# A change to a kernel

A Trainium2 kernel in raw Bass. Each change is traced through the code before it is run; then its result is given, and at the end why.

## The inputs

From the reference program:

~~~python
D_MODEL = 1024
BATCH = 1
SEQ = 512
DEPTH = 2
DEC_BATCH = 8
DEC_SEQ = 1
PAST_LEN = 4096
PAGE_SIZE = 128
N_EVEN = (DEPTH + 1) // 2
N_ODD = DEPTH // 2
POOL_WINDOWS = (2, 4, 8, 16)
POOL_GROUPS = len(POOL_WINDOWS)
POOL_WIDTH = D_MODEL // 2
POOL_GW = POOL_WIDTH // POOL_GROUPS
POOL_BUF = max(POOL_WINDOWS) - 1
MLSTM_HEADS = 4
MLSTM_WIDTH = D_MODEL // 2
MLSTM_HEAD_DIM = MLSTM_WIDTH // MLSTM_HEADS
MLSTM_CHUNK = 128
MIX_WIDTH = POOL_WIDTH + MLSTM_WIDTH
IN_AB = POOL_WIDTH + 4 * MLSTM_WIDTH + 2 * MLSTM_HEADS
S5_GROUP_WIDTH = 16
S5_GROUPS = D_MODEL // S5_GROUP_WIDTH
S5_STATE = 64
S5_CHUNK = 128
S5_DT_MIN = 1e-3
S5_DT_MAX = 1e-1
MOE_GROUPS = 4
MOE_EXPERTS_PER_GROUP = 8
MOE_EXPERTS = MOE_GROUPS * MOE_EXPERTS_PER_GROUP
MOE_TOP_K = 2
MOE_HIDDEN = 256
RMS_EPS = 1e-6
kernel_name = 'hybrid_pool_mlstm_s5_hmoe_step'
~~~

The reference program's inputs, by name, type and shape:

~~~text
x_prompt: float32 [1, 512, 1024]
x_sample: float32 [8, 1, 1024]
state_pool: float32 [1, 8, 15, 512]
state_mlstm_c: float32 [1, 8, 4, 128, 128]
state_mlstm_n: float32 [1, 8, 4, 128]
state_mlstm_m: float32 [1, 8, 4]
state_s5_re: float32 [1, 8, 64, 64]
state_s5_im: float32 [1, 8, 64, 64]
norm_mix: float32 [2, 1024]
norm_ffn: float32 [2, 1024]
norm_final: float32 [1024]
w_in_ab: float32 [1, 1024, 2568]
b_gates: float32 [1, 8]
pool_w: float32 [1, 4, 128, 128]
pool_scale: float32 [1, 512]
w_out_ab: float32 [1, 1024, 1024]
s5_lam_re: float32 [1, 64, 64]
s5_lam_im: float32 [1, 64, 64]
s5_log_step: float32 [1, 64]
s5_b_re: float32 [1, 64, 64, 16]
s5_b_im: float32 [1, 64, 64, 16]
s5_c_re: float32 [1, 64, 16, 64]
s5_c_im: float32 [1, 64, 16, 64]
s5_d: float32 [1, 1024]
w_glu: float32 [1, 1024, 2048]
moe_w_group: float32 [2, 1024, 4]
moe_b_group: float32 [2, 4]
moe_w_expert: float32 [2, 1024, 32]
moe_b_expert: float32 [2, 32]
moe_w_gate: float32 [2, 32, 1024, 256]
moe_w_up: float32 [2, 32, 1024, 256]
moe_w_down: float32 [2, 32, 256, 1024]
~~~

## The kernel

This version passes the check below. Parts that the changes do not touch are left out, as marked.

~~~python
from contextlib import ExitStack
from math import pi
import numpy as np
import concourse.bass as bass
from concourse import mybir
F32 = mybir.dt.float32
I32 = mybir.dt.int32
ALU = mybir.AluOpType
ACT = mybir.ActivationFunctionType
AX = mybir.AxisListType.X
P = 128
D = 1024
# ... lines 13 to 22 left out
PAIRS = GU // 2
CW = 16
L = P // CW
NCH = SEQ // L
# ... lines 27 to 29 left out
E = 32
CAP = 64
ROUNDS = -(-NT // CAP)
EP = E // 2
# ... lines 34 to 37 left out
KQ = 4 * CW
KZERO = (L - 1) * KQ
KROW = 2 * (KZERO + L * KQ)
CONST = {}
_at = 0
for _name, _n in [("ident", P), ("before", P), ("ones", P), ("causal", P), ("window", 4 * NS),
                  ("iota", P), ("reve", E), ("revg", 4), ("tokid", 10),
                  ("row", 10), ("ramp", 4 * CW), ("head", 4 * P), ("last", P), ("diag", CW)]:
# ... lines 46 to 48 left out
def constants():
# ... lines 50 to 69 left out
    t = np.arange(CW)
# ... lines 71 to 77 left out
    put("diag", (p[:, None] % CW == t[None, :]).astype(np.float32))
# ... lines 79 to 142 left out
def bass_hybrid_step(nc, T):
    ctx = ExitStack()
    with ctx:
        sems = {}
        def sem(name):
            if name not in sems:
                sems[name] = ctx.enter_context(nc.semaphore(name))
            return sems[name]
        arena = ctx.enter_context(nc.sbuf_tensor("arena", [P, ARENA], F32))
        idx_list = ctx.enter_context(nc.sbuf_tensor("idx_list", [P, EP], I32))
        idx_dest = ctx.enter_context(nc.sbuf_tensor("idx_dest", [P, EP], I32))
# ... lines 154 to 157 left out
        def place(at, *shape, parts=P, base=0):
            n = int(np.prod(shape))
            assert at + n <= ARENA
            a = arena[base:base + parts, at:at + n]
            if len(shape) == 2:
                a = a.rearrange("p (a b) -> p a b", a=shape[0])
            if len(shape) == 3:
                a = a.rearrange("p (a b c) -> p a b c", a=shape[0], b=shape[1])
            if len(shape) == 4:
                a = a.rearrange("p (a b c d) -> p a b c d", a=shape[0], b=shape[1], c=shape[2])
            return a
# ... lines 169 to 171 left out
        def spread(a, n):
            a = a.unsqueeze(len(a.shape))
            return a.broadcast_to(tuple(a.shape[:-1]) + (n,))
        def spread_mid(a, n):
            a = a.unsqueeze(1)
            return a.broadcast_to((a.shape[0], n) + tuple(a.shape[2:]))
        ident, before, ones, causal = const("ident"), const("before"), const("ones"), const("causal")
# ... lines 179 to 213 left out
        WL = small(EP)
        empty = small(EP)
        A = STAGE_AT
# ... lines 217 to 247 left out
        TU = [place(A + 34128 + 528 * b, 528) for b in range(2)]
# ... lines 249 to 255 left out
        qs = place(A + 1536, H, P, parts=NS)
        DB = place(A + 41524, NS * H)
        WGU = [[[place(A + 4096 * b, KC, 512) for b in range(2)]],
               [[place(A + at + 4096 * b, KC, 512) for b in range(2)] for at in (8192, 24736, 32928)]]
        WGU[1][0][1], WGU[1][1][0] = (place(A + at, KC, 512) for at in (24736, 12288))
        WD = [[[place(A + 8192 + 2048 * b, 4, 512) for b in range(2)]],
              [[place(A + at + 2048 * b, 4, 512) for b in range(2)] for at in (0, 20480, 16384)]]
        XG = [[place(A + at + D * b, D) for b in range(2)] for at in (12288, 4096)]
        XT = [place(A + at, KC, P) for at in (14336, 6144)]
        SIL = [[place(A + 15360 + P * b, P) for b in range(2)], [place(A + at, P) for at in (42400, 41120)]]
        ACTB = [[place(A + at + P * b, P) for b in range(2)] for at in (15616, 41248)]
        AT = [[place(A + at + P * b, P) for b in range(2)] for at in (15872, 41504)]
        OHR = [[place(A + 17536 + P * q, P) for q in range(10)],
               [place(A + 41120 + P * q, P) for q in range(10)]]
        OHR_AGAIN = [[place(A + 16128 + P * q, P) for q in range(10)],
                     [place(A + 7168 + P * q, P) for q in range(8)] + ACTB[1]]
        PICK = [place(A + at, 5, P) for at in (16768, 41760)]
        HELD = [place(A + at, 5, P) for at in (16128, 7168)]
        HELD_TMP = [place(A + at, P) for at in (16768, 7808)]
        HELD_BY = [place(A + at, 2, 2) for at in (16896, 7936)]
        YE = [[place(A + 17408 + D * b, D) for b in range(2)], [GB, place(A + 7168, D)]]
        YL = [place(A + at, 2, 512) for at in (18432, 7168)]
        YG = [[[place(A + at, D) for at in (D * t, late)] for t, late in enumerate((5120, 6144, 7168, 17408, 14336))],
              [[place(A + at + D * j, D) for j in range(2)] for at in (12288, 14336, 28832, 30880)]]
        YG[1].append([place(A + at, D) for at in (20480, 22528)])
        HB = [[place(A + at, D) for at in (27904, 28928, 31040)], [place(A + 22592, D), place(A + 23616, D), GB]]
        HTB = [[place(at + 1024 * b, KC, P) for b in range(2)] for at in (A + 25824, A + 16384)]
        CIN = [place(A + 20224 + 512 * n, PAIRS, CW) for n in range(2)]
        VR = [place(at, 2, L, CW) for at in (A + 21248, A + 19456)]
        VI = [place(at, 2, L, CW) for at in (A + 21504, A + 19712)]
        TURNED = [place(A + 21696 + 2048 * half, 2, PAIRS // 2, NCH) for half in range(2)]
        TMP = place(A + 25824, PAIRS // 2, NCH)
        turn_ = [place(A + 26848 + 32 * n, PAIRS) for n in range(27)]
        PARAMS = place(A + 26848 + 32 * 27, 5 * PAIRS)
        param_ = [PARAMS[:, PAIRS * n:PAIRS * n + PAIRS] for n in range(5)]
        UNIT = [(turn_[12 + 2 * k], turn_[13 + 2 * k]) for k in range(6)]
        S5_AT = A + 21760
        BBR, BBI = place(S5_AT, PAIRS, CW), place(S5_AT + 512, PAIRS, CW)
# ... lines 294 to 299 stand in the diff
        BTMP = [place(A + 30016 + 512 * n, PAIRS, CW) for n in range(2)]
        M = place(A + 24736, PAIRS, 2, P)
        GR, GI = place(A + 32928, PAIRS, L + 1, CW), place(A + 37536, PAIRS, L + 1, CW)
        HC = place(A + 32928, 5, D)
        HX = place(A, GU, TILES, CW)
        HS = place(A + 4096, D)
        JUNK = [place(A + 5120, D), place(A + 38048, D)]
        PAD = place(A + 12288, GU, 2 * CW, parts=XSROWS)
        U = place(A + 5120, GU, UC)
        HR, HI = place(A, PAIRS, SC), place(A + 2304, PAIRS, SC)
        HALF_AT = [A + 10240, A + 24736]
        TS, TC = ([place(at + n, PAIRS // 2, NCH) for at in HALF_AT] for n in (0, 1024))
        RRI = [place(at + 2048, 2, PAIRS // 2, NCH) for at in HALF_AT]
        YK = [place(at, L, 512) for at in HALF_AT]
        TURNS = [place(at, 2 * PAIRS // 2 * NCH) for at in HALF_AT]
        TMQ = [place(at, 2, 4, NCH) for at in (A + 4608, A + 18432)]
        SZ = place(scratch_at + 256, 2, PAIRS, NS)
        BD = [place(A + 19456 + 1024 * n, PAIRS, 2 * CW) for n in range(2)]
        R8 = [place(A + 19456 + 1024 * half, PAIRS // 2, NCH) for half in range(2)]
        KS = place(S5_AT, 2, L, KQ)
        H0R, H0I = place(S5_AT + 1664, PAIRS * NS), place(S5_AT + 1920, PAIRS * NS)
        SHR, SHI = (place(S5_AT + 2176 + 256 * n, PAIRS, NS) for n in range(2))
        SHT = place(scratch_at, PAIRS, NS)
        SKIP = place(A + 21504, KC, CW)
        HEND = place(A + 23296, 2, PAIRS)
        TT = [place(at, 2 * 4, L * KQ) for at in (A + 14336, A + 28832)]
        YT = place(A + 18432, KC, NT)
        WGL_HALVES = [place(at, KC // 2, D) for at in (A + 14336, A + 28832)]
        WGL = place(A + 32928, KC, D)
        SIG = [place(A + 5120 + 512 * b, 512) for b in range(2)]
        GT = [place(A + 6144 + 512 * b, 512) for b in range(2)]
        SUM = place(A + 7168, 2, 512, parts=NS)
        def y_views(q, b):
            out = YK[q // 4][0:SC, :, (q % 4) * P:(q % 4 + 1) * P]
            return (out.rearrange("p l (j b c) -> p b j l c", b=2, c=CW)[:, b],
                    slot("y", q)[0:SC, b, :].rearrange("p (j l c) -> p j l c", j=4, l=L))
        hd, yd, kp = T["hd"], (T["yd0"], T["yd1"]), T["kp"]
        sdk, sdq, sdd = T["sdk"], T["sdq"], T["sdd"]
# ... lines 338 to 340 left out
        def taps(eng, s, half):
            rows = kp.rearrange("(j c) (n w) -> c n j w", c=CW, n=2)
            at = KZERO - KQ * s
            eng.dma_start(TT[half][CW * s:CW * s + CW], rows[:, half, :, at:at + L * KQ]
                          ).then_inc(sem(f"taps_in_{half}"), 16)
        def taps_of_group(pr, b):
            return TT[pr // 16][:, 2 * (pr % 4) + b].rearrange("p (l q c) -> p q l c", l=L, q=4)[:, pr % 16 // 4]
# ... lines 348 to 351 left out
        def first_slots(step, g, l, k):
# ... lines 353 to 355 left out
            scale = rstd[0:n, t:t + 1].unsqueeze(1).broadcast_to((n, 2, 2))
            step(g.tensor_tensor(by, ohp[0:n, t, :, 0:2], scale, ALU.mult))
            for j in range(2):
                hot = OHR[l][5 * j + t][0:n].rearrange("p (e s) -> p e s", e=2)
                out = (HELD[l][0:n, k], HELD_TMP[l][0:n])[j].rearrange("p (e s) -> p e s", e=2)
                step(g.tensor_tensor(out, hot, spread(by[:, j], CAP), ALU.mult))
            return g.tensor_tensor(HELD[l][0:n, k], HELD[l][0:n, k], HELD_TMP[l][0:n], ALU.add)
        def by_group(a):
            return a.rearrange("p (g c) -> p g c", c=CW)
# ... lines 365 to 397 left out
        def _(sp):
# ... lines 399 to 423 left out
            for n in range(10):
# ... lines 425 to 443 left out
                if n in (5, 7):
                    width = 2 * NT * D // P // 10
                    zeros = KZ.rearrange("p k n -> p (k n)")[:, 0:width].unsqueeze(1).broadcast_to((P, 10, width))
# ... lines 447 to 480 left out
            def load_gate_up(l, e, i, s):
                sp.dma_start(WGU[l][i][s], T["w_gu"][l][bass.ds(e, 1)].rearrange("e p k n -> p (e k) n")
                             ).then_inc(sem(f"wgu_in_{l}_{i}_{s}"), 16)
            def load_down(l, p, i, b):
                sp.dma_start(WD[l][i][b], T["w_down"][l][b][bass.ds(p, 1)].rearrange("j p k n -> p (j k) n")
                             ).then_inc(sem(f"wd_in_{l}_{i if l else b}"), 16)
            def experts(l):
                def turns(r):
# ... lines 489 to 496 left out
                    if not isinstance(r, int):
# ... lines 498 to 501 left out
                    if l == 0 or not isinstance(r, int):
# ... lines 503 to 507 left out
                    if l == 0:
                        with sp.Fori(0, EP - 1) as p:
                            pair(p, 0)
                    else:
                        with sp.Fori(0, 4) as k:
                            for i in range(3):
                                pair(3 * k + i, i)
                        pair(12, 0)
                turns(0)
                if l == 0:
                    sp.wait_ge(sem(f"gu_done_{l}"), E)
                    sp.wait_ge(sem(f"xt_done_{l}"), E + 4)
                sp.wait_ge(sem(f"y_out_{l}_1"), 112)
                sp.wait_ge(sem(f"y_out_{l}_0"), 128)
                for k, t in enumerate(combined_order(l)):
                    for j in range(2):
                        at = NT * j + P * t
                        load(YG[l][t][j][0:ROWS[t]], yd[l][at:at + ROWS[t]], f"tile_in_{t}")
                    if l and k == 0:
                        load(GB, T["norms"][4], "norm_in")
                sp.wait_ge(sem("most_ready"), l + 1)
                n = sp.value_load(most[0:1, l:l + 1], min_val=0, max_val=NT)
                with sp.If(n > CAP):
                    with sp.Fori(1, ROUNDS) as r:
                        with sp.If(n > r * CAP):
                            turns(r)
                    if l:
                        sp.wait_ge(sem(f"rounds_done_{l}"), 1)
                        load(GB, T["norms"][4], "norm_in")
                    sp.wait_ge(sem(f"rounds_done_{l}"), 14)
            sp.wait_ge(sem("x_mixed"), 1)
            for n in range(2):
                load(CIN[n], T["s5_cb"][n], "s5_in")
            experts(0)
            sp.wait_ge(sem("turns_out"), 48)
            sp.wait_ge(sem("down_done_0"), E)
            def load_turns(half):
                load(TURNS[half], T["turns"].rearrange("p (h n) -> h p n", h=2)[half], f"turns_in_{half}")
# ... lines 546 to 551 stand in the diff
            sp.dma_start(kv[:, :, KZERO:KROW // 2], KS.rearrange("p n l w -> p n (l w)")).then_inc(sem("taps_out"), 16)
            sp.wait_ge(sem("taps_out"), 16)
            sp.wait_ge(sem("h_2"), 5)
            for s in range(L // 2):
                taps(sp, s, 0)
            ring.wait_full(sp, "zs", 1)
            load_turns(1)
            for s in range(L // 2, L):
                taps(sp, s, 0)
            ring.wait_full(sp, "zs", 7)
            for s in range(L // 2):
                taps(sp, s, 1)
            sp.wait_ge(sem("ends_ready"), 4)
            sp.dma_start(T["s5_p"], HEND).then_inc(sem("stored"), 16)
            sp.dma_start(T["s5_sr"], SHR).then_inc(sem("stored"), 16)
            sp.dma_start(T["s5_si"], SHI).then_inc(sem("stored"), 16)
            ring.wait_full(sp, "y", 3)
            load(WGL_HALVES[0], T["w_glu"][0][:, 0:4], "w_in_0")
            ring.wait_full(sp, "y", 7)
            load(WGL_HALVES[1], T["w_glu"][0][:, 4:8], "w_in_1")
            load(WGL, T["w_glu"][1], "w_out_in")
            ring.wait_full(sp, "yT", KC - 1)
            for s in range(2):
                load_gate_up(1, s, 0, s)
            for b in range(2):
                load_down(1, 0, 0, b)
            ring.wait_full(sp, "gl", 0, TILES)
            for s in range(2):
                load_gate_up(1, 2 + s, 1, s)
            sp.wait_ge(sem("routed"), routed(1, "main", 4))
            for s in range(2):
                load_gate_up(1, 4 + s, 2, s)
            sp.wait_ge(sem("routed"), routed(1, "lg", 4))
            for b in range(2):
                load_down(1, 2, 2, b)
            sp.wait_ge(sem("h_out"), 160)
            for b in range(2):
                load_down(1, 1, 1, b)
# ... lines 590 to 598 left out
        def _(pe):
# ... lines 600 to 607 left out
            pe.sem_inc(sem("m_turned"), 2)
# ... lines 609 to 742 left out
            def router(l, x, tokens_of, w, w_ready):
                emitted = [0]
                def done(mm, *job):
# ... lines 746 to 750 left out
                def main(k, *between):
# ... lines 752 to 757 left out
                    if i == TILES:
                        if l == 0:
                            pe.wait_ge(sem("mlstm_parts"), 4)
                        done(sample_product(o, x, lambda kc: w[:, kc]), "main", k)
# ... lines 762 to 772 left out
                    done(mm, "main", k)
                def transpose(k):
# ... lines 775 to 785 left out
                    done(mm, "tr", k)
                def logits(k):
# ... lines 788 to 797 left out
                    done(mm, "lg", k)
                def position(k):
# ... lines 800 to 808 left out
                    if k != 1:
                        done(mm, "pos", k)
# ... lines 811 to 852 left out
                done(pe.matmul(total_slot(l), ones, both, start=True, stop=True), "total", 0)
# ... lines 854 to 865 left out
            def experts(l):
                def turns(r):
                    if not isinstance(r, int):
# ... lines 869 to 874 left out
                    if isinstance(r, int):
# ... lines 876 to 878 left out
                    pe.sem_inc(sem("marks"), 1)
# ... lines 880 to 885 left out
                    def loads(i):
                        return -(-(EP - i) // SLOTS[l])
# ... lines 888 to 900 left out
                    def pair(p, half, i, lap, follows=True):
# ... lines 902 to 911 left out
                        if isinstance(r, int) and not follows:
# ... lines 913 to 921 left out
                        if l == 0 and isinstance(r, int):
                            pe.wait_ge(sem("v_ready"), p + 1)
                            pe.wait_ge(sem("m_copied"), p + 1)
                            for j in range(2):
                                for ri in range(2):
                                    mm = pe.transpose(ps[:, 4 + j, P * (1 + ri):P * (2 + ri)],
                                                      (VR, VI)[ri][half][:, j].rearrange("p l c -> p (l c)"),
                                                      ident)
                            mm.then_inc(sem("m_turned"), 1)
                    if not isinstance(r, int):
                        for s in range(2):
                            tokens(0, 0, s)
                    if l == 0:
                        with pe.Fori(0, EP // 2 - 1) as k:
                            for half in range(2):
                                pair(2 * k + half, half, 0, 2 * k + half)
                        if isinstance(r, int):
                            pe.wait_ge(sem("most_ready"), l + 1)
                            most_rows = pe.value_load(most[0:1, l:l + 1], min_val=0, max_val=NT)
                        pair(EP - 2, 0, 0, EP - 2)
                        pair(EP - 1, 1, 0, EP - 1, follows=False)
                    else:
# ... lines 944 to 946 left out
                        if isinstance(r, int):
                            pe.wait_ge(sem("most_ready"), l + 1)
                            most_rows = pe.value_load(most[0:1, l:l + 1], min_val=0, max_val=NT)
                        for p in range(12, EP):
                            pair(p, p % 2, p % 3, p // 3, follows=p < EP - 1)
                    if isinstance(r, int):
# ... lines 953 to 1005 left out
            def tap_products(n):
                ring.wait_free(pe, "k", n)
                o = slot("k", n)[:, 0, :]
                for pb in range(4):
                    for pq in range(4):
                        pr = 16 * n + 4 * pb + pq
                        out = o[32 * pq:32 * pq + 32, pb * P:(pb + 1) * P]
                        pe.matmul(out, BD[0][:, pr], GR[:, pr, 0:L], start=True, stop=False)
                        mm = pe.matmul(out, BD[1][:, pr], GI[:, pr, 0:L], start=False, stop=True)
# ... lines 1015 to 1052 left out
            def from_states(pr):
                for h_, g_ in ((HR, GR), (HI, GI)):
                    for b, out in enumerate(outs_of(pr)):
                        half = slice(64 * b, 64 * b + 64)
                        mm = pe.matmul(out, h_[half, pr], g_[half, pr, 1:L + 1], start=False, stop=h_ is HI,
# ... lines 1058 to 1064 left out
            def turned(kc):
# ... lines 1066 to 1068 left out
                transposes(("yT", kc), [(o[:, l // 4, (l % 4) * SC:(l % 4 + 1) * SC],
                                         YK[kc // 4][0:SC, l, at:at + P]) for l in range(L)])
# ... lines 1071 to 1081 left out
            pe.wait_ge(sem("taps_in_0"), 16 * L)
# ... lines 1083 to 1094 left out
            pe.wait_ge(sem("taps_in_1"), 16 * L)
# ... lines 1096 to 1154 left out
        def cmul(tt, outr, outi, ar_, ai_, br_, bi_, x1, x2, sign=1):
            tt(x1, ai_, bi_, ALU.mult)
            tt(outr, ar_, br_, ALU.mult)
            tt(outr, outr, x1, ALU.subtract if sign > 0 else ALU.add)
            tt(x2, ar_, bi_, ALU.mult)
            tt(outi, ai_, br_, ALU.mult)
            tt(outi, outi, x2, ALU.add if sign > 0 else ALU.subtract)
        mag8, lbr, lbi, qr_, qi_, t1, t2 = sp_[:7]
        par_mag8, par_lbr, par_lbi, par_qr, par_qi = param_
        def phases(tt, half, m):
            def unit(a):
                return spread(a[:, PAIRS // 2 * half:PAIRS // 2 * (half + 1)], m)
# ... lines 1167 to 1173 left out
        def _(act):
# ... lines 1175 to 1210 left out
            for n in range(4):
# ... lines 1212 to 1215 left out
                for b in range(2):
                    step(a.copy(in_time(UE[:, n, CW:CW + SEQ], b),
                                src[:, b, 0:2 * P].rearrange("p (i m) -> p i m", i=2)))
                give(act, a.copy(us[:, n], src[:, 1, 2 * P:2 * P + NS]), "z", n)
                if n == 0:
                    act.wait_ge(sem("s5_by_pool"), 1)
                    step(a.activation(par_mag8, turn_a, ACT.Exp, scale=float(L)))
# ... lines 1223 to 1256 left out
            def make_bd(q, step):
                act.wait_ge(sem("s5_by_pool"), 2)
                step(a.copy(BD[q], before[:, 0:1].unsqueeze(1).broadcast_to((P, PAIRS, 2 * CW))))
                for g2 in range(2):
                    ins = a.copy(BD[q][64 * g2:64 * g2 + 64, :, CW * g2:CW * g2 + CW],
                                 (BBR, BBI)[q][64 * g2:64 * g2 + 64])
# ... lines 1263 to 1265 left out
            def clear_pad(step):
                step(a.copy(PAD.rearrange("p g c -> p (g c)"),
                            before[0:XSROWS, 0:1].broadcast_to((XSROWS, 2 * D))))
            def fill_pad(step):
                rows_ = by_group(HS[0:NS])
                step(a.copy(PAD[0:NS, :, CW:2 * CW], rows_))
                a.copy(PAD[XSROWS - NS:XSROWS, :, 0:CW], rows_).then_inc(sem("pad_ready"), 1)
# ... lines 1273 to 1317 left out
                    step(a.activation(warm, ident[:, 0:1], ACT.Sqrt))
                look_at(4)
                tile_root(act, n, ORDER[4], 4)
                normal(4)
                act.wait_ge(sem("softmax_args"), l + 1)
                step(a.activation(gexp, gexp, ACT.Exp))
                a.activation(dexp, dexp, ACT.Exp).then_inc(sem("softmax_exps"), 1)
                for b in range(2):
                    act.wait_ge(sem("first_rows"), 2 * l + b + 1)
                    a.copy(XG[l][0][:, 512 * b:512 * b + 512], main_slot(l, 0)[:, b, :]).then_inc(sem("first_copied"), 1)
            def experts(l):
                def turns(r):
                    if isinstance(r, int):
                        step(a.activation(warm, ident[:, 0:1], ACT.Silu))
                    act.sem_inc(sem("marks"), 1)
                    def pair(p, last=False):
                        n = 2 * p + E * r
                        for s in range(2):
                            act.wait_ge(sem(f"gu_done_{l}"), n + s + 1)
                            act.wait_ge(sem(f"act_ready_{l}"), n + 2)
                            a.activation(SIL[l][s], ps[:, 2 + s, 0:P], ACT.Silu).then_inc(sem(f"silu_{l}"), 1)
                        if last:
                            act.wait_ge(sem("picks_by_pe"), 6 * l + 1)
                            step(a.copy(PICK[l][:, 0:4].rearrange("p t n -> p (t n)"), ps[:, 0, :]))
                            a.copy(PICK[l][:, 4], pick_slot(4)).then_inc(sem("picks_by_act"), 1)
                            act.wait_ge(sem(f"y_out_{l}_1"), 112)
                            act.wait_ge(sem(f"down_done_{l}"), E)
                            a.activation(YL[l][:, 1], ps[:, 7, :], ACT.Copy, scale=WL[:, EP - 1:EP]
                                         ).then_inc(sem("picks_by_act"), 1)
                    with act.Fori(0, EP - 1) as p:
                        pair(p)
                    if isinstance(r, int):
                        act.wait_ge(sem("most_ready"), l + 1)
                        most_rows = act.value_load(most[0:1, l:l + 1], min_val=0, max_val=NT)
                    pair(EP - 1, isinstance(r, int))
                    act.sem_inc(sem("marks"), 1)
                    if isinstance(r, int):
                        return most_rows
# ... lines 1356 to 1361 stand in the diff
                        make_bd(q, step)
                    clear_pad(step)
                for k, t in enumerate(combined_order(l)):
                    act.wait_ge(sem(f"combined_{l}"), k + 1)
                    tile_squares(act, 2 * l + 2, t, JUNK[l], k)
                    tile_root(act, 2 * l + 2, t, k)
                if l == 0:
                    act.wait_ge(sem("h_2"), 4)
                    fill_pad(step)
                with act.If(n > CAP):
                    with act.Fori(1, ROUNDS) as r:
                        with act.If(n > r * CAP):
                            turns(r)
                    act.wait_ge(sem(f"rounds_done_{l}"), 1)
                    for t in range(5):
                        a.activation(JUNK[l], X[:, t, :], ACT.Square, accum_out=ss[:, t:t + 1]
                                     ).then_inc(sem(f"rounds_done_{l}"), 1)
                        act.wait_ge(sem(f"rounds_done_{l}"), t + 2)
                    act.wait_ge(sem(f"rounds_done_{l}"), 7)
                    a.activation(root, var, ACT.Sqrt).then_inc(sem(f"rounds_done_{l}"), 1)
                    act.wait_ge(sem(f"rounds_done_{l}"), 14)
                    if l == 0:
                        done = [14]
                        def again(ins):
                            done[0] += 1
                            ins.then_inc(sem(f"rounds_done_{l}"), 1)
                            act.wait_ge(sem(f"rounds_done_{l}"), done[0])
                        clear_pad(again)
                        fill_pad(again)
            router(0, lambda k: None)
            experts(0)
            def taps_of(n):
                take(act, "k", n)
                give(act, a.copy(KS[:, n].rearrange("p l (q c) -> p q l c", q=4),
                                 slot("k", n)[:, 0, :].rearrange("p (q l c) -> p q l c", q=4, l=L)), "k", n)
            for n in range(2):
                taps_of(n)
            zeros = before[:, 0:1]
            def decays(half):
                step(a.copy(R8[half], spread(mag8[:, PAIRS // 2 * half:PAIRS // 2 * (half + 1)], NCH)))
                a.copy(R8[half][:, :, 0:1], zeros.unsqueeze(1).broadcast_to((P, PAIRS // 2, 1))
# ... lines 1403 to 1422 left out
            for s in range(L // 2, L):
# ... lines 1424 to 1465 left out
        def _(dve):
# ... lines 1467 to 1496 left out
            step(v.memset(UE[:, :, 0:CW], 0.0))
# ... lines 1498 to 1506 left out
            for l in range(2):
                tt(WR[l], WR[l], spread(GK[:, l], 36), ALU.mult)
# ... lines 1509 to 1522 left out
            stt(lf, lf, 0.0, tr_, ALU.min, ALU.subtract)
# ... lines 1524 to 1526 left out
            tt(ar[:, 0:SEQ], li[:, 0:SEQ], bc_[:, 0:SEQ], ALU.subtract)
# ... lines 1528 to 1534 left out
            stt(er[:, 0:SEQ], bc_[:, 0:SEQ], -1.0, mr[:, 0:SEQ], ALU.mult, ALU.subtract)
# ... lines 1536 to 1539 left out
            for g_ in range(4):
                w = 2.0 ** -(g_ + 1)
                tt(sos[:, g_], slot_flat("ws")[:, g_ * NS:(g_ + 1) * NS], us[:, g_], ALU.add)
                ins = v.scalar_tensor_tensor(DT[:, g_, SEQ:NT], sos[:, g_], w, us[:, g_], ALU.mult, ALU.subtract)
# ... lines 1544 to 1555 left out
            tt(SM[:, 4:8], SG[:, 0:4], SG[:, 4:8], ALU.subtract)
            tt(SM[:, 8:12], SM[:, 4:8], m0s, ALU.max)
            tt(SM[:, 0:4], m0s, SM[:, 8:12], ALU.subtract)
            tt(SM[:, 4:8], SM[:, 4:8], SM[:, 8:12], ALU.subtract)
# ... lines 1560 to 1581 left out
            for c in range(TILES):
# ... lines 1583 to 1604 left out
                if c == 0:
                    dve.wait_ge(sem("gate_exps"), 3)
                    tt(ks, ks, spread(SM[:, 4:8], P), ALU.mult)
                    tt(n0s, n0s, spread(SM[:, 0:4], P), ALU.mult)
# ... lines 1609 to 1616 left out
            tt(qs, sq, spread(sden[:, 4:8], P), ALU.mult)
# ... lines 1618 to 1660 left out
            def choose(l, k):
# ... lines 1662 to 1673 left out
                tt(me[0:n].rearrange("p (g k) -> p g k", g=4), el.rearrange("p (g k) -> p g k", g=4),
                   spread(gneg[0:n], 8), ALU.add)
# ... lines 1676 to 1687 left out
                tt(ids[0:n, t], ohp[0:n, t], spread(tokid, E), ALU.mult)
# ... lines 1689 to 1718 left out
            tt(CS, CS, spread(DB, P), ALU.mult)
            kb4 = KB.rearrange("p (n h) k -> p n h k", h=H)
            tt(kb4, kb4, spread(vs.rearrange("p h n -> p n h"), P), ALU.mult)
# ... lines 1722 to 1730 left out
            def router(l, produce):
# ... lines 1732 to 1760 left out
                tt(gexp, LG[:, :, 0:4], spread(gmax, 4), ALU.subtract)
                tt(dexp, m2, m1, ALU.subtract)
# ... lines 1763 to 1773 left out
                for j in range(2):
                    tt(ohw[:, :, j], ohp[:, :, j], spread(pw_[:, j], E), ALU.mult)
# ... lines 1776 to 1790 left out
            def tokens_out(l, n, b):
                dve.wait_ge(sem(f"xt_done_{l}"), n + b + 5)
                v.tensor_tensor(XT[l][:, 4 * b:4 * b + 4], ps[:, b, :].rearrange("p (k t) -> p k t", k=4),
                                spread(GK[:, l, 4 * b:4 * b + 4], P), ALU.mult).then_inc(sem(f"xt_ready_{l}"), 1)
# ... lines 1795 to 1797 left out
            def rows_of_lists(l, src, step):
                held, second = hit[:, 0, 0:EP], hit[:, 1, 0:EP]
                of_pairs(held, src, step)
                step(v.tensor_scalar(empty, held, 0.0, 65536.0, ALU.is_equal, ALU.mult))
                step(v.tensor_scalar(second, held, NT + 0.5, -float(NT), ALU.is_gt, ALU.mult))
                step(v.scalar_tensor_tensor(held, held, -1.0, empty, ALU.add, ALU.add))
                step(v.tensor_tensor(idx_list[:, :], held, second, ALU.add))
                return held, second
            def experts(l):
                def lists_again(r):
                    n = 26
                    def lstep(ins, k):
                        ins.then_inc(sem(f"list_steps_{l}"), 1)
                        dve.wait_ge(sem(f"list_steps_{l}"), n * r + k - n)
                    at = [17]
                    def nstep(ins):
                        at[0] += 1
                        lstep(ins, at[0])
                    for q in range(10):
                        v.tensor_scalar(OHR_AGAIN[l][q], const("iota"), RK.rearrange("p j t -> p (j t)")[:, q:q + 1],
                                        None, ALU.is_equal).then_inc(sem(f"list_steps_{l}"), 1)
                    dve.wait_ge(sem(f"list_steps_{l}"), n * r + 10 - n)
                    dve.sem_inc(sem(f"lists_{l}"), 1)
                    lstep(v.tensor_scalar(QR, RK, 0.0, None, ALU.is_ge), 11)
                    lstep(v.scalar_tensor_tensor(QR, RK, float(CAP), QR, ALU.is_lt, ALU.mult), 12)
                    lstep(v.tensor_scalar(CC, QR, -65536.0, 65536.0, ALU.mult, ALU.add), 13)
                    lstep(v.tensor_tensor(idx_back[:, :], const("row"), CC.rearrange("p j t -> p (j t)"), ALU.add), 14)
                    lstep(v.tensor_tensor(CC, CC, EID, ALU.add), 15)
                    lstep(v.tensor_tensor(CC, CC, RK, ALU.add), 16)
                    lstep(v.tensor_scalar(RK, RK, -float(CAP), None, ALU.add), 17)
                    dve.wait_ge(sem(f"list_done_{l}"), 2 * r + 1)
                    held, _ = rows_of_lists(l, ps[:, 0, 0:E], nstep)
                    dve.sem_inc(sem(f"lists_{l}"), 1)
                    nstep(v.tensor_copy(idx_dest[:, :], held))
                    dve.wait_ge(sem(f"list_done_{l}"), 2 * r + 2)
                    nstep(v.tensor_copy(WL[0:CAP], ps[0:CAP, 1, 0:E:2]))
                    nstep(v.tensor_copy(WL[CAP:P], ps[CAP:P, 1, 1:E:2]))
                    assert at[0] == n
                    dve.sem_inc(sem(f"lists_{l}"), 1)
# ... lines 1837 to 1844 stand in the diff
                                            ).then_inc(sem(f"act_ready_{l}"), 1)
                        for s in range(2):
                            dve.wait_ge(sem(f"at_done_{l}"), n + s + 1)
                            v.tensor_copy(AT[l][s], ps[:, 4 + s, 0:P]).then_inc(sem(f"at_ready_{l}"), 1)
                        if follows:
                            for b in range(2):
                                tokens_out(l, n + 2, b)
                        if last:
                            dve.wait_ge(sem(f"y_out_{l}_1"), 112)
                            dve.wait_ge(sem(f"down_done_{l}"), E - 1)
                            v.tensor_scalar(YL[l][:, 0], ps[:, 6, :], WL[:, EP - 1:EP], None, ALU.mult
                                            ).then_inc(sem(f"y_ready_{l}"), 2)
                        else:
                            if not (isinstance(k, int) and isinstance(r, int) and k + r == 0):
                                gone = 16 * k + 128 * r
                                if half and not isinstance(r, int):
                                    gone = gone - 16
                                dve.wait_ge(sem(f"y_out_{l}_{half}"), gone)
                            w = WL[:, bass.ds(p, 1)].broadcast_to((P, 512))
                            for b in range(2):
                                dve.wait_ge(sem(f"down_done_{l}"), n + b + 1)
                                v.tensor_tensor(YE[l][half][:, 512 * b:512 * b + 512], ps[:, 6 + b, :], w, ALU.mult
                                                ).then_inc(sem(f"y_ready_{l}"), 1)
                        if l == 0 and isinstance(r, int):
                            dve.wait_ge(sem("m_turned"), p + 3)
                            v.tensor_copy(M[:, bass.ds(2 * p, 2)].rearrange("p j r n -> p j (r n)"),
                                          ps[:, 4:6, P:3 * P]).then_inc(sem("m_copied"), 1)
                    if not isinstance(r, int):
                        for s in range(2):
                            tokens_out(l, E * r, s)
                    if isinstance(r, int):
                        ts(QR, RK, float(CAP), None, ALU.is_lt)
                        ts(CC, QR, -65536.0, 65536.0, ALU.mult, ALU.add)
                        tt(CC, CC, EID, ALU.add)
                        tt(CC, CC, RK, ALU.add)
                        for t in range(5):
                            ts(PICK[l][:, t], const("last"), CC[:, 0, t:t + 1], None, ALU.is_equal)
                            stt(PICK[l][:, t], const("last"), CC[:, 1, t:t + 1], PICK[l][:, t], ALU.is_equal, ALU.add)
# ... lines 1883 to 1889 left out
                    if isinstance(r, int):
# ... lines 1891 to 1893 left out
                    pair(E // 2 - 1, E // 4 - 1, 1, False, isinstance(r, int))
                    if isinstance(r, int):
# ... lines 1896 to 1934 left out
                    else:
                        dve.wait_ge(sem(f"more_in_{l}"), 160 * r)
                        dve.sem_inc(sem("marks"), 1)
# ... lines 1938 to 1992 left out
            def states(half, first, count):
                prs = slice(PAIRS // 2 * half + first, PAIRS // 2 * half + first + count)
                x, y, tc, ts_ = (a_[:, first:first + count] for a_ in (RRI[half][:, 0], RRI[half][:, 1],
# ... lines 1996 to 2001 left out
                tt(hr[:, :, 1:NCH], hr[:, :, 1:NCH], y[:, :, 0:n], ALU.subtract)
# ... lines 2003 to 2061 left out
        def _(pool):
# ... lines 2063 to 2090 left out
            pool.sem_inc(sem("s5_by_pool"), 1)
# ... lines 2092 to 2121 left out
            ring.wait_full(pool, "ws")
            for g in range(4):
                src = UE[:, g]
                for q in range(g + 1):
                    d = 2 ** q
                    dst = TU[q % 2]
                    step(g_.tensor_tensor(dst[:, 2 * d - 1:528], src[:, 2 * d - 1:528], src[:, d - 1:528 - d], ALU.add))
                    src = dst
                other = TU[(g + 1) % 2]
                step(g_.tensor_scalar(other[:, CW:528], src[:, CW:528], 2.0 ** -(g + 1), None, ALU.mult))
                ramp = const("ramp")[:, CW * g:CW * g + CW]
                step(g_.tensor_tensor(other[:, CW:2 * CW], src[:, CW:2 * CW], ramp, ALU.mult))
                step(g_.tensor_tensor(DT[:, g, 0:SEQ], other[:, CW:528], UE[:, g, CW:528], ALU.subtract))
                if g == 0:
                    pool.wait_ge(sem("early_parts"), 2)
                pool.sem_inc(sem("pool_mixed"), 1)
            pool.wait_ge(sem("s5_in"), 64)
            cmul(tt, BBR, BBI, spread(qr_, CW), spread(qi_, CW), BIN[0], BIN[1], BTMP[0], BTMP[1])
            step(g_.memset(PWR[:, :, 0], 1.0))
            step(g_.memset(PWI[:, :, 0], 0.0))
            for j in range(1, L + 1):
                cmul(tt, PWR[:, :, j], PWI[:, :, j], PWR[:, :, j - 1], PWI[:, :, j - 1], lbr, lbi, t1, t2)
            for j in range(L):
                step(g_.tensor_copy(BACKR[:, :, j], PWR[:, :, L - 1 - j]))
                step(g_.tensor_copy(BACKI[:, :, j], PWI[:, :, L - 1 - j]))
            pool.sem_inc(sem("s5_by_pool"), 1)
            def experts(l):
                pool.wait_ge(sem("x_tile"), 10 * l + 5)
                for k in range(4):
                    pool.wait_ge(sem("ranked"), 5 * l + k + 1)
                    first_slots(step, g_, l, k).then_inc(sem("first_held"), 1)
                    pool.wait_ge(sem("first_held"), 5 * l + k + 1)
                pool.wait_ge(sem("kz_out"), 48)
                pool.wait_ge(sem("h_out"), 80 * l + 80)
                def matrices(p, half, t):
                    done = [0]
                    def mul_add(out, a, b, c, d, op, tmp):
# ... lines 2159 to 2165 stand in the diff
                        return a[:, two].unsqueeze(2).broadcast_to((P, 2, n, CW))
                    pr_, pi_ = spread(PWR[:, two], CW), spread(PWI[:, two], CW)
# ... lines 2168 to 2180 stand in the diff
                    def gather(p, half):
                        t = p + 16 * r
                        now = idx_now[:, half:half + 1]
                        pool.wait_ge(sem(f"xt_done_{l}"), 2 * t + 2)
                        pool.sem_inc(sem("marks"), 1)
                        g_.tensor_copy(now, idx_list[:, bass.ds(p, 1)]).then_inc(sem(f"idx_{l}"), 1)
                        pool.wait_ge(sem(f"idx_{l}"), t)
                        pool.sem_inc(sem("marks"), 1)
                        g_.indirect_dma_start(out=XG[l][half], out_offset=None, in_=hd,
                                              in_offset=bass.IndirectOffsetOnAxis(ap=now, axis=0),
                                              bounds_check=NT - 1, oob_is_err=False
                                              ).then_inc(sem(f"xg_in_{l}_{half}"), 16)
                    def scatter(p, half):
                        now = idx_now[:, 2 + half:3 + half]
                        pool.wait_ge(sem(f"y_ready_{l}"), 2 * p + E * r + 4)
                        pool.sem_inc(sem("marks"), 1)
                        g_.tensor_copy(now, idx_dest[:, bass.ds(p, 1)]).then_inc(sem(f"idx_dest_{l}"), 1)
                        pool.wait_ge(sem(f"idx_dest_{l}"), p + EP * r + (1 if isinstance(r, int) else 0))
                        pool.sem_inc(sem("marks"), 1)
                        g_.indirect_dma_start(out=yd[l], out_offset=bass.IndirectOffsetOnAxis(ap=now, axis=0),
                                              in_=YE[l][half], in_offset=None,
                                              bounds_check=2 * NT - 1, oob_is_err=False
                                              ).then_inc(sem(f"y_out_{l}_{half}"), 16)
                    def build(p, half):
                        if l == 0 and isinstance(r, int):
                            matrices(p, half, p)
                    if not isinstance(r, int):
                        gather(0, 0)
                    gather(1, 1)
                    gather(2, 0)
                    pool.wait_ge(sem(f"lists_{l}"), 3 * r + 3)
                    pool.sem_inc(sem("marks"), 1)
                    if l == 0 and isinstance(r, int):
                        pool.wait_ge(sem("stored"), 16 * 7)
                        pool.wait_ge(sem("s5_in"), 96)
                        step(g_.tensor_scalar(CIN[1], CIN[1], -1.0, None, ALU.mult))
                    build(0, 0)
                    if isinstance(r, int):
                        pool.wait_ge(sem("most_ready"), l + 1)
                        most_rows = pool.value_load(most[0:1, l:l + 1], min_val=0, max_val=NT)
                    with pool.Fori(0, EP // 2 - 2) as k:
# ... lines 2222 to 2225 left out
                    scatter(EP - 4, 0)
                    gather(EP - 1, 1)
                    build(EP - 3, 1)
                    scatter(EP - 3, 1)
                    build(EP - 2, 0)
                    scatter(EP - 2, 0)
                    build(EP - 1, 1)
                    if not isinstance(r, int):
                        scatter(EP - 1, 1)
                        for s in range(2):
                            pool.wait_ge(sem(f"y_out_{l}_{s}"), 128 * r + 128 - 16 * s)
                        pool.sem_inc(sem("marks"), 1)
                        for j in range(2):
                            if j:
                                pool.wait_ge(sem(f"more_in_{l}"), 160 * r - 80)
                                pool.sem_inc(sem("marks"), 1)
                            for t in range(5):
                                m = ROWS[t]
                                g_.indirect_dma_start(out=X[0:m, t], out_offset=None, in_=yd[l],
                                                      in_offset=bass.IndirectOffsetOnAxis(
# ... lines 2246 to 2248 left out
                    if isinstance(r, int):
# ... lines 2250 to 2261 left out
            tt(SKIP, spread_mid(const("diag"), KC), spread(DSK, CW), ALU.mult)
            def add_turned(q):
# ... lines 2264 to 2266 left out
                tt(out[:, 1], out[:, 1], tmp[:, 0], ALU.subtract)
# ... lines 2268 to 2274 left out
            def last_states(half):
                prs = slice(PAIRS // 2 * half, PAIRS // 2 * (half + 1))
                x, y, tc, ts_ = (a_[:, :, NCH - 1] for a_ in (RRI[half][:, 0], RRI[half][:, 1], TC[half], TS[half]))
                part = SHT[:, 0:PAIRS // 2, 0]
                pool.wait_ge(sem("scanned"), half + 1)
                for end, a_, b_, op in ((HEND[:, 0, prs], x, y, ALU.subtract), (HEND[:, 1, prs], y, x, ALU.add)):
                    tt(end, a_, tc, ALU.mult)
# ... lines 2282 to 2284 left out
            pool.wait_ge(sem("s5_in"), 128)
            for o, x, y, op in ((SHR, H0R, H0I, ALU.subtract), (SHI, H0I, H0R, ALU.add)):
                x, y = (z.rearrange("p (r n) -> p r n", n=NS) for z in (x, y))
                tt(o, x, spread(lbr, NS), ALU.mult)
                tt(SHT, y, spread(lbi, NS), ALU.mult)
# ... lines 2290 to 2314 left out
def kernel(**inputs):
# ... lines 2316 to 2320 left out
    def rep(a):
        return np.broadcast_to(a, (P,) + a.shape)
# ... lines 2323 to 2331 left out
    down = n["moe_w_down"].reshape(2, EP, 4, P, 2, 512).transpose(0, 4, 1, 3, 2, 5)
    glu = n["w_glu"][0]
    arrays = dict(
# ... lines 2335 to 2348 left out
        s5_ls=groups(np.broadcast_to(n["s5_log_step"][0][:, None], (GU, 64))),
# ... lines 2350 to 2378 left out
~~~

## The check

Each version is built for the chip and then run in the instruction-level simulator with its race detector on. The run must end, and the outputs must be finite and agree with the reference within bounds. A version can fail by a data race, a semaphore race, a deadlock, NaN or inf, wrong values, a read of memory that it has not written, or a refusal by the build. The simulator fills memory that was never written with NaN and refuses most reads of bytes that still belong to an earlier tile. The race detector takes semaphore waits and drains, with what follows from them, as order. Queue order serves between TensorE's matmuls and transposes, except in the row-tile case below; on another engine it does not order a compute instruction's write after an earlier compute instruction's read, whatever the distance. It also counts as data races, when nothing orders them, two engines on one PSUM bank and 32-partition quadrant, reads included; two matmuls from different row tiles of one tiling mode into one bank and quadrant; and two Pool instructions in which different Q7 cores both read or both write the same 16 partitions, the cores being counted from each operand's start partition. A wait on an engine's compute instruction covers its earlier compute instructions. Most reads of SBUF or PSUM bytes last written under another tensor's name are refused, padding included.

## Change 1, to the kernel above

~~~diff
--- before.py
+++ after.py
@@ -294,6 +294,7 @@
         sp_ = [place(S5_AT + 1024 + 32 * n, PAIRS) for n in range(20)]
         PWR, PWI = place(S5_AT + 1664, PAIRS, L + 1), place(S5_AT + 1952, PAIRS, L + 1)
         GTMP = place(S5_AT + 2240, 2, L + 1, CW)
+        VTMP = place(A + 42144, 2, L, CW)
         BACKR, BACKI = place(S5_AT + 1024 + 320, PAIRS, L), place(S5_AT + 2528, PAIRS, L)
         DSK = place(S5_AT + 2952, KC)
         BIN = [place(A + 24736 + 512 * n, PAIRS, CW) for n in range(2)]
@@ -546,6 +547,7 @@
             load_turns(0)
             sp.wait_ge(sem("kz_out"), 48)
             sp.wait_ge(sem("v_ready"), EP)
+            sp.wait_ge(sem("g_ready"), EP)
             load(H0R, T["s5_h0r"], "s5_in")
             load(H0I, T["s5_h0i"], "s5_in")
             sp.wait_ge(sem("taps_ready"), 1)
@@ -1356,6 +1358,7 @@
                 n = turns(0)
                 step(a.activation(warm, ident[:, 0:1], ACT.Sqrt))
                 if l == 0:
+                    act.wait_ge(sem("g_ready"), EP)
                     act.wait_ge(sem("v_ready"), EP)
                     act.wait_ge(sem("m_turned"), EP + 2)
                     for q in range(2):
@@ -1837,8 +1840,24 @@
                 def turns(r):
                     if not isinstance(r, int):
                         lists_again(r)
+                    def inputs_of(p, half):
+                        two = bass.ds(2 * p, 2)
+                        br_, bi_ = (a_[:, two].unsqueeze(2).broadcast_to((P, 2, L, CW)) for a_ in (BBR, BBI))
+                        pr_, pi_ = spread(BACKR[:, two], CW), spread(BACKI[:, two], CW)
+                        dve.wait_ge(sem("s5_by_pool"), 2)
+                        dve.wait_ge(sem("m_turned"), p + 1)
+                        done = 0
+                        for out, other, op in ((VR[half], (br_, bi_), ALU.subtract), (VI[half], (bi_, br_), ALU.add)):
+                            for o, x, y, f in ((out, pr_, other[0], ALU.mult), (VTMP, pi_, other[1], ALU.mult),
+                                               (out, out, VTMP, op)):
+                                done += 1
+                                v.tensor_tensor(o, x, y, f).then_inc(sem("v_steps"), 1)
+                                dve.wait_ge(sem("v_steps"), 6 * p + done)
+                        dve.sem_inc(sem("v_ready"), 1)
                     def pair(p, k, half, follows, last=False):
                         n = 2 * p + E * r
+                        if l == 0 and isinstance(r, int):
+                            inputs_of(p, half)
                         for s in range(2):
                             dve.wait_ge(sem(f"silu_{l}"), n + s + 1)
                             v.tensor_tensor(ACTB[l][s], SIL[l][s], ps[:, 2 + s, P:2 * P], ALU.mult
@@ -2159,7 +2178,7 @@
                         for o, x, y, f in ((out, a, b, ALU.mult), (tmp, c, d, ALU.mult), (out, out, tmp, op)):
                             done[0] += 1
                             g_.tensor_tensor(o, x, y, f).then_inc(sem("matrix_steps"), 1)
-                            pool.wait_ge(sem("matrix_steps"), 12 * t + done[0])
+                            pool.wait_ge(sem("matrix_steps"), 6 * t + done[0])
                             pool.sem_inc(sem("marks"), 1)
                     two = bass.ds(2 * p, 2)
                     def by_step(a, n):
@@ -2168,13 +2187,7 @@
                     cr_, nci = by_step(CIN[0], L + 1), by_step(CIN[1], L + 1)
                     mul_add(GR[:, two], pr_, cr_, pi_, nci, ALU.add, GTMP)
                     mul_add(GI[:, two], pr_, nci, pi_, cr_, ALU.subtract, GTMP)
-                    pr_, pi_ = spread(BACKR[:, two], CW), spread(BACKI[:, two], CW)
-                    br_, bi_ = by_step(BBR, L), by_step(BBI, L)
-                    pool.wait_ge(sem("m_turned"), t + 1)
-                    pool.sem_inc(sem("marks"), 1)
-                    mul_add(VR[half], pr_, br_, pi_, bi_, ALU.subtract, GTMP[:, :, 0:L])
-                    mul_add(VI[half], pr_, bi_, pi_, br_, ALU.add, GTMP[:, :, 0:L])
-                    pool.sem_inc(sem("v_ready"), 1)
+                    pool.sem_inc(sem("g_ready"), 1)
                 def turns(r):
                     pool.wait_ge(sem(f"lists_{l}"), 3 * r + 2)
                     pool.sem_inc(sem("marks"), 1)
~~~

### Trace

1. The hunks in order.
 - Layout: new `VTMP` at `A + 42144`, shape (2, L, CW), 256 words a partition.
 - SP: a wait on `g_ready` ≥ EP (16) before the `H0R`/`H0I` loads.
 - ACT: the same wait before `make_bd`.
 - DVE: `inputs_of(p, half)` at the head of each layer 0, round 0 `pair`. It writes `VR`, `VI`, `VTMP`, reads `BBR`, `BBI`, `BACKR`, `BACKI`, and uses `v_steps` and `v_ready`.
 - Pool `mul_add`: the `matrix_steps` factor goes from 12 to 6.
 - Pool `matrices`: both V products and the `m_turned` wait go; `v_ready` becomes `g_ready`.

2. Space for `VTMP`. L = 128/16 = 8, so it spans A+42144 to A+42400. `GI` holds 32·9·16 = 4608 words from A+37536 and ends at A+42144, so the two touch without overlap. `SIL[1][0]` starts at A+42400 and reaches A+42528, so the arena already covers the new range.

3. Who else owns those bytes? `OHR[1]` with q = 8, 9 and `PICK[1]` (A+41760 to 42400) overlap, but both belong to layer 1. DVE waits after every step on `v_steps`, the last being 6·15+6 = 96, before moving on, so its layer 0 accesses are complete before any layer 1 use. Layer 0 experts use `SIL[0]`, `PICK[0]`, `OHR[0]` and `YE[0]`, all below A+19456. Earlier occupants between A+41556 and A+42400 would be declared in lines 217 to 247, which are left out.

4. Pool count. `matrices` calls `mul_add` twice, three increments each. At p = 0 the waits are 1..6, at p = 7 they are 43..48, at p = 15 they are 91..96. Each equals the total after that instruction, so `6 * t + done[0]` fits.

5. DVE count. Two outputs of three operations give six. For p = 0: 1..6; p = 7: 43..48; p = 15: 91..96. Each product is complete before the combining operation reads it, and `VTMP` is rewritten only after the combining read was awaited. The Trainium skill's Vector engine page says that DRAIN does not make a same-engine read-after-write safe; here `dve.wait_ge(sem("v_steps"), 6 * p + done)` does.

6. Formula. Old VR = BACKR·br − BACKI·bi and VI = BACKR·bi + BACKI·br. New: `(pr_, other[0])` minus `(pi_, other[1])` with other = (br, bi), then plus with (bi, br). They are identical. Shapes are all (P, 2, 8, 16): `spread` appends CW to (P, 2, 8), and `unsqueeze(2)` inserts L into (P, 2, 16).

7. Operand legality. All operands are fp32 SBUF at partition 0, so no two inputs start in different quadrants and the page's hang condition does not arise. Three free dimensions are what the skill's DVE layout allows for tensor-tensor, and DVE already indexes with `bass.ds` in the `M` copy.

8. Are the inputs ready? Pool writes `BBR` with `cmul` and `BACKR`/`BACKI` with `step`, then does its second `s5_by_pool` increment before `experts`. DVE waits for 2. `TURNED[0]` (A+21696 to 23744) overlaps `BBR` and the tail of `VI[0]`; what freed `BBR` for Pool stands in omitted lines, and the wait likely covers that tail of `VI[0]` too.

9. Reuse of the V slots. PE starts `m_turned` at 2 and adds 1 per pair. DVE at p waits p+1. For p = 2 that is 3, met by pair 0's transposes; for p = 15 it is 16, met by pair 13. Pairs 0 and 1 ask 1 and 2, met by the initial increment. PE reads slot p%2 only after `v_ready` ≥ p+1, and DVE increments that after waiting for all six steps.

10. Could DVE and PE block each other? DVE raises `v_ready` to p+1 first in pair p and waits `m_turned` p+3 last. PE in pair p needs `v_ready` p+1 and the `m_copied` count left by earlier pairs. DVE entering pair p needs only PE's pair p−2. Pool no longer waits on PE in `build`, and `s5_by_pool` 2 precedes its experts. No cycle shows.

11. Readers of G. `tap_products` reads `GR`, `GI`, `BD`. ACT builds `BD` only after `g_ready` 16, which Pool raises after its awaited last step. `BD` (A+19456 to 21504) also covers `CIN` and V slots: Pool's `CIN` reads are closed by `g_ready`, DVE's V writes by `v_ready`, PE's reads by `m_turned` 18. PE's own wait for `BD` stands in omitted lines; it would carry ACT's order with it.

12. Overwriters of the inputs. ACT's `KS` (S5_AT to +1024) covers `BBR`/`BBI` and follows both waits. `H0R`/`H0I` cover `PWR`, `PWI` and part of `GTMP`, last used by Pool; SP's `g_ready` wait closes them. `SHI` (S5_AT+2432 to 2688) overlaps `BACKI` (+2528 to 2784), now read by DVE. Pool writes it after `s5_in` 128, which needs the H0 loads, which needed `v_ready` 16. Ordered.

13. `SKIP` (A+21504 to 21632) lies on `VI[0]`, last written at p = 14. Pool's `scatter(EP - 2, 0)` waits `y_ready` 32, raised by DVE after `inputs_of(14)`. PE's read of that slot was not covered by the removed wait either, which reached only 16; its order lies in omitted lines.

14. What order did the move drop? Pool waited `stored` ≥ 112, `s5_in` ≥ 96, `kz_out` and `h_out` before its V writes. DVE waits for none of these in `inputs_of(0)`. V does not read `CIN`, so `s5_in` 96 is not needed. The question is whether a pending store reads V, `VTMP` or early `M` bytes. `M` of pairs 0 and 1 covers A+24736 to 25760, exactly within `BIN`, which was loaded and consumed before `s5_by_pool` 2. From pair 2 on, DVE's `y_out` wait of 16 precedes the `M` copy, and that scatter follows Pool's `stored` wait.

15. For V itself, SP loads `CIN` (A+20224 to 21248) between the V slots after `x_mixed` with no printed `stored` wait, which suggests this neighbourhood is free by then. For `VTMP`, and V of pairs 0 and 1, the sources of the seven stores are not printed. This stays an open risk, not a fault shown.

16. Weighing. Counts, formula, slot reuse and later overwriters all close. The riskiest new access is DVE's first `VTMP` write at A+42144 without the `stored` wait; on the printed layout it clears `GI` and the layer 0 buffers, and the only threat is an unseen occupant, which would give a data race. For `VR`/`VI` the line that closes the reuse is `dve.wait_ge(sem("m_turned"), p + 1)`. The forecast is a pass, with a data race as the main alternative.

Verdict before the run: it passes the check (chance of passing: 70 in 100).

### Result

The version passed the check. It also gave the right result on a Trainium2 chip.

## Why change 1 passed

A near version failed with a data race:

~~~text
RaceCondition: Single-core race (core 0)
WRITE(arena) without proper synchronization with prior op READ(arena) which is Pool instruction #433, but this WRITE is only synchronized with Pool instructions through #428. The current op is SDMA packets on HWDGE queue of SP (qSPDynamicHW) engines 0,1,2,3,4,5,6,7,8,9,10,11,12,13,14,15 (#141 on engine 0).
Prior Instruction I-9391 :  PL TensorTensor out=[dt.float32@arena_set+52312:[[52992, 128], [1, 288]]] in=[dt.float32@arena_set+34150:[[52992, 128], [1, 18], [0, 16]], dt.float32@arena_set+31672:[[52992, 128], [16, 2], [0, 9], [1, 16]]] op=AluOpType.mult  update:S[matrix_steps]++1
[cut]
~~~

From that version to this one:

~~~diff
--- before.py
+++ after.py
@@ -548,4 +548,5 @@
             sp.wait_ge(sem("kz_out"), 48)
             sp.wait_ge(sem("v_ready"), EP)
+            sp.wait_ge(sem("g_ready"), EP)
             load(H0R, T["s5_h0r"], "s5_in")
             load(H0I, T["s5_h0i"], "s5_in")
~~~

It holds because both halves of the split work are awaited before their inputs are overwritten. Pool now raises only `g_ready` and DVE raises `v_ready`. SP therefore cannot infer from `v_ready` ≥ 16 that Pool has finished reading `PWR` and `PWI`. In the kernel before the change, Pool raised `v_ready` after all four products, so that single wait protected the G reads too.

The near version lacks `sp.wait_ge(sem("g_ready"), EP)` ahead of the H0 loads. Its message names a Pool multiply with a 288-element output, a first input shaped 18 by broadcast 16, and a second input shaped 2, broadcast 9, 16. That fits `pr_ * nci` of `mul_add(GI[:, two], ...)`. The three offsets, set against the layout of `GI`, `PWR` and `CIN[1]`, give A = 10456 and p = 15: A+37536+4320 = 52312, and A+23424+270 = 34150. Those last 18 words of `PWR`, `S5_AT` + 1934 to 1952, lie inside `H0I` (`S5_AT` + 1920 to 2176). The SP write is thus likely the `H0I` load, ordered only through Pool #428.

With the wait, `pool.sem_inc(sem("g_ready"), 1)` follows each pair's last awaited `matrix_steps`. The rule comes from the message and the check: a DMA write needs an order after an earlier engine read, by semaphore waits or drains and what follows from them.

The trace in hindsight. The forecast was right. Step 12 decided it: "SP's `g_ready` wait closes them" names the line whose absence races in the near version. Step 12 also says "`H0R`/`H0I` cover `PWR`, `PWI` and part of `GTMP`". They end at `S5_AT` + 2176, while `GTMP` starts at `S5_AT` + 2240; `SHR` and `SHI` are what reach it. They do cover 288 words of `PWR` and 224 of `PWI`.

Step 10 says that DVE entering pair p needs only PE's pair p−2, and step 16 credits the `m_turned` p+1 wait with closing the slot reuse. For p ≥ 1, DVE has already waited for `m_turned` p+2 before the `M` copy of pair p−1, which takes PE's pair p−1. That earlier wait already orders the reuse, and the p+1 wait adds nothing to it.

Steps 3, 8, 11, 13 and 15 lean on left-out lines: earlier occupants, what freed `BBR`, PE's wait for `BD`, PE's last read of `VI[0]`, and the sources of the seven stores. The pass settles the doubt of steps 14 to 16 for the simulator: no race from DVE starting without the `stored` wait.

To carry over. When work signalled by one semaphore is split over two engines, go through every consumer of the old signal and check which overwritten inputs each engine still reads. Each consumer needs a wait, direct or through a chain of other waits, that covers the reads its write would overtake.
